# A change to a kernel

A Trainium2 kernel in raw Bass. Each change is traced through the code before it is run; then its result is given, and at the end why.

## The inputs

From the reference program:

~~~python
D_MODEL = 1024
BATCH = 1
SEQ = 256
DEPTH = 2
HEAD_DIM = 64
FOX_HEADS = 4
SB_HEADS = 4
MLA_HEADS = 4
MLA_Q_RANK = 256
MLA_KV_RANK = 128
MLA_NOPE_DIM = 64
MLA_ROPE_DIM = 32
MLA_V_DIM = 128
ROPE_THETA = 10000.0
BLOCK_Q = 128
FOX_W = FOX_HEADS * HEAD_DIM
SB_W = SB_HEADS * HEAD_DIM
MLA_W = MLA_HEADS * MLA_V_DIM
MIX_W = FOX_W + SB_W + MLA_W
IN_SPLITS = (FOX_W, FOX_W, FOX_W, FOX_HEADS, SB_W, SB_W, SB_W, MLA_Q_RANK, MLA_KV_RANK, MLA_ROPE_DIM)
IN_W = sum(IN_SPLITS)
PEER_HEADS = 8
PEER_NKEYS = 128
PEER_EXPERTS = PEER_NKEYS * PEER_NKEYS
PEER_QDIM = 128
PEER_TOPK = 16
TOKEN_CHUNK = 128
PLE_DIM = 256
EPS = 1e-6
kernel_name = "hymba_fox_stickbreak_mla_peer_trunk"
_drawn_inputs = setup_inputs
def setup_inputs(seed: int = 0) -> dict:
    key = jax.random.key(seed)
    ks = jax.random.split(key, 24)
    f32 = jnp.float32
    def normal(k, shape, scale):
        return jax.random.normal(k, shape, f32) * scale
    def gain(k, shape):
        return 1.0 + 0.02 * jax.random.normal(k, shape, f32)
    return {
        "x": normal(ks[0], (BATCH, SEQ, D_MODEL), 1.0),
        "p": normal(ks[1], (DEPTH, BATCH, SEQ, PLE_DIM), 1.0),
        "positions": jnp.broadcast_to(jnp.arange(SEQ, dtype=jnp.int32), (BATCH, SEQ)),
        "norm_mix_g": gain(ks[2], (DEPTH, D_MODEL)),
        "w_in": normal(ks[3], (DEPTH, D_MODEL, IN_W), D_MODEL ** -0.5),
        "b_forget": jax.random.uniform(ks[4], (DEPTH, FOX_HEADS), f32, 1.0, 5.0),
        "mla_q_norm_g": gain(ks[5], (DEPTH, MLA_Q_RANK)),
        "w_uq": normal(ks[6], (DEPTH, MLA_Q_RANK, MLA_HEADS * (MLA_NOPE_DIM + MLA_ROPE_DIM)), MLA_Q_RANK ** -0.5),
        "mla_kv_norm_g": gain(ks[7], (DEPTH, MLA_KV_RANK)),
        "w_ukv": normal(ks[8], (DEPTH, MLA_KV_RANK, MLA_HEADS * (MLA_NOPE_DIM + MLA_V_DIM)), MLA_KV_RANK ** -0.5),
        "mix_out_norm_g": gain(ks[9], (DEPTH, MIX_W)),
        "w_o": normal(ks[10], (DEPTH, MIX_W, D_MODEL), MIX_W ** -0.5),
        "norm_ffn_g": gain(ks[11], (DEPTH, D_MODEL)),
        "peer_w_query": normal(ks[12], (DEPTH, D_MODEL, PEER_HEADS * PEER_QDIM), D_MODEL ** -0.5),
        "peer_sub_keys": normal(ks[13], (DEPTH, PEER_HEADS, 2, PEER_NKEYS, PEER_QDIM // 2), (PEER_QDIM // 2) ** -0.5),
        "peer_u": normal(ks[14], (DEPTH, PEER_EXPERTS, D_MODEL), D_MODEL ** -0.5),
        "peer_v": normal(ks[15], (DEPTH, PEER_EXPERTS, D_MODEL), PEER_HEADS ** -0.5),
        "w_ple": normal(ks[16], (DEPTH, PLE_DIM, D_MODEL), PLE_DIM ** -0.5),
        "ple_norm_g": gain(ks[17], (DEPTH, D_MODEL)),
        "w_ple_gate": normal(ks[18], (DEPTH, D_MODEL, D_MODEL), D_MODEL ** -0.5),
        "final_norm_g": gain(ks[19], (D_MODEL,)),
    }
def setup_inputs(seed=0):
    import zlib
    import numpy as np
    out = dict(_drawn_inputs(seed))
    spreads = {}
    factors = {'mla_q_norm_g': 2.987, 'ple_norm_g': 24.427, 'final_norm_g': 8.086}
    for name, (base, spread) in spreads.items():
        noise = np.random.default_rng([zlib.crc32(name.encode()), seed]).standard_normal(out[name].shape)
        drawn = base * np.exp(spread * noise) if base else spread * noise
        out[name] = __import__('jax').numpy.asarray(drawn.astype(out[name].dtype))
    for name, factor in factors.items():
        out[name] = (out[name] * factor).astype(out[name].dtype)
    return out
~~~

## The kernel

This version passes the check below. Parts that the changes do not touch are left out, as marked.

~~~python
from contextlib import ExitStack
import numpy as np
import concourse.bass as bass
from concourse import mybir
ALU = mybir.AluOpType
ACT = mybir.ActivationFunctionType
AX_X = mybir.AxisListType.X
F32 = mybir.dt.float32
I32 = mybir.dt.int32
U32 = mybir.dt.uint32
P = 128
D = 1024
KT = D // P
SEQ, TILES, DEPTH = 256, 2, 2
STEPS = DEPTH * TILES
HEADS, HD = 4, 64
NOPE, ROPE, VD = 64, 32, 128
QK = NOPE + ROPE
QR, KVR = 256, 128
FOX_SCALE, MLA_SCALE = HD ** -0.5, QK ** -0.5
IN_W = 3 * 256 + 4 + 3 * 256 + QR + KVR + ROPE
EPS = 1e-6
PH, NKEY, TOPK = 8, 128, 16
EXPERTS = NKEY * NKEY
# ... lines 25 to 33 stand in the diff
WHOLE = PAIRS - 2 * TAIL
HALF = ROPE // 2
AHEAD = 5
FIRST = 1
NEAR = 2
TAIL_COLS = D // 4
# ... lines 40 to 44 left out
IN_LOADS = [("in", k) for k in range(KT)]
REST_LOADS = [("out", k) for k in range(OUT_HELD)]
EMBED_LOADS = [("gate", k) for k in range(KT // 2)]
CHUNKS = [[(0, 1), (1, 2), (2, 4), (4, 6), (6, 8)]] + [[(0, 2), (2, 4), (4, 6), (6, 8)]] * (STEPS - 1)
def layer_tile(s):
    return s // TILES, s % TILES
# ... lines 51 to 63 stand in the diff
HELD_SLAB = 3.2
FRONT = [5] + [IN_SLAB] * KT
LEAVE = [2, 2, 3]
EARLY = 2
HOPS = [2, 2, 2, 3, 3, 2, 2, 4, 4, 3, 2.5, 2, 2, 1.5, 1.5]
HOPS_LATE = [3, 3, 3, 3, 3.5, 2, 1.5, 3.5, 3, 2.5, 2, 2, 2, 1.5, 1.5]
# ... lines 70 to 77 left out
def window_turns(w):
    turns = HEAD + LATE_LEAVE + CHOOSE * 3 if w == 0 else embed_turns(w - 1)
    if w == 0:
        return turns + HOPS_LATE + REST + CHOOSE * NEAR + CHOOSE[0:2] * (len(CHUNKS[1]) - NEAR) + [2]
    if w + 1 < STEPS:
        hops = HOPS_LATE if (w + 1) % TILES else HOPS
        return turns + (FRONT + LEAVE if w >= 1 else []) + hops + REST + CHOOSE * len(CHUNKS[w + 1]) + [2]
    return turns + [2, 2, 96]
def gate_heads(s, c):
    if s == 0:
        return slice(*CHUNKS[s][c])
    if s == 1 and c == NEAR - 1:
        return slice(0, CHUNKS[s][c][1])
    if c == len(CHUNKS[s]) - 1:
        return slice(CHUNKS[s][NEAR][0] if s == 1 else 0, PH)
    return None
def gates_until(s, k):
    parts = [(i, gate_heads(i, c)) for i in range(STEPS) for c in range(len(CHUNKS[i]))]
# ... lines 96 to 122 left out
def walk(stream, parts):
# ... lines 124 to 128 left out
    for w in range(STEPS):
        parts["begin"](w)
        turn = Shares(stream, w)
        if w == 0:
            for c in range(1, len(CHUNKS[0])):
# ... lines 134 to 138 left out
        if w + 1 < STEPS:
# ... lines 140 to 143 left out
            for c in range(len(CHUNKS[w + 1])):
# ... lines 145 to 156 left out
def trunk(nc, x, p_t, pos, gains, forget_b, ffn_g, final_g, w_in, w_latent, w_out, w_query, keys,
          rows, w_ple, w_gate, consts, out):
    with ExitStack() as ctx:
        def sb(name, shape, dt=F32):
            return ctx.enter_context(nc.sbuf_tensor(name, shape, dt))
        def sem(name):
            return ctx.enter_context(nc.semaphore(name))
        ring = sb("ring", [P, RING, 2 * D])
        wring = sb("wring", [P, WRING, WSLOT])
        h = sb("h", [P, TILES, D])
# ... lines 167 to 172 left out
        gn = sb("gn", [P, DEPTH, G_W])
        fb = sb("fb", [P, DEPTH, HEADS])
        held = sb("held", [P, HELD, WSLOT])
        held_latent = sb("held_latent", [P, 6 * 256])
        held_keys = sb("held_keys", [P, PH * NKEY])
        lifts = sb("lifts", [P, TILES, D])
        posi = sb("posi", [P, TILES], I32)
# ... lines 180 to 191 stand in the diff
        FT = sb("FT", [P, SEQ])
        peak = sb("peak", [P, 2, HEADS])
        den = sb("den", [P, 2, HEADS])
        ffn_r = sb("ffn_r", [P, 2])
        ssq = sb("ssq", [P, 3])
        inv = sb("inv", [P, 4, 3])
# ... lines 198 to 201 left out
        gate = sb("gate", [P, 2, PAIRS])
# ... lines 203 to 209 left out
        bank = [ctx.enter_context(nc.psum_tensor(f"bank{i}", [P, 512], F32)) for i in range(6)]
# ... lines 211 to 219 left out
        probsT = wa[:, 1024:2048].rearrange("p (t c) -> p t c", t=2)
        soft = wa[:, 0:1024].rearrange("p (t c) -> p t c", t=2)
# ... lines 222 to 235 left out
        qf = wb[:, 1024:1024 + HEADS * QK].rearrange("p (h c) -> p h c", h=HEADS)
        kf = wb[:, 1408:1408 + HEADS * QK].rearrange("p (h c) -> p h c", h=HEADS)
        qTm = y[:, 512:1024].rearrange("p (h c) -> p h c", h=HEADS)
        sin, cos = ang, turns_n
        top_f = top_i[:].bitcast(F32)
        part_f, part_id = (y[:, i * 256:(i + 1) * 256].rearrange("p (h two k) -> p h two k", two=2, h=PH) for i in range(2))
# ... lines 242 to 248 stand in the diff
        h_tail = wa[:, 0:1024].rearrange("p (r n) -> p r n", r=2)
        result_tail = wa[:, 1024:2048].rearrange("p (r n) -> p r n", r=2)
        sig_tail = wb[:, 0:1024].rearrange("p (r n) -> p r n", r=2)
        turned_tail = ((bank[0][:, 0:256], bank[0][:, 256:512]), (bank[1][:, 0:256], acc[:, 0, 0:256]))
        gate_parts = (bank[3], acc[:, 1, :])
        ids_tail = ids[:, 0, 0:2 * TAIL]
        gate_tail = gate[:, 0, 0:2 * TAIL]
# ... lines 256 to 260 left out
        def query_place(g):
            b, col = ((2, 0), (3, 0), (2, 1), (3, 1), (2, 0))[g]
            a, z = CHUNKS[0][g]
            return bank[b][:, col * P:(col + z - a) * P]
        def query_slot(hd, s):
            return PH // 2 + hd % (PH // 2) if s == 0 else hd
        def work_slot(hd, s):
            return (0, 6, 5, 6, 5, 6, 5, 6)[hd] if s == 0 else hd
        def score(hp, s):
            hd, half = divmod(hp, 2)
            b, col = divmod(hd, 4)
# ... lines 272 to 274 left out
        x_in = [sem(f"x_in{t}") for t in range(TILES)]
        consts_in = sem("consts_in")
        small_in = sem("small_in")
        pT_in = [sem(f"pT_in{l}") for l in range(DEPTH)]
# ... lines 279 to 285 left out
        held_in = [sem(f"held_in{i}") for i in range(HELD)]
        lift_read = sem("lift_read")
        lift_made = sem("lift_made")
        lift_copied = sem("lift_copied")
# ... lines 290 to 302 left out
        dve_done = sem("dve_done")
# ... lines 304 to 317 left out
        heads_ready = sem("heads_ready")
# ... lines 319 to 337 left out
        lom_ready = sem("lom_ready")
        rest_ready = sem("rest_ready")
        stick_sum = sem("stick_sum")
        stick_ready = sem("stick_ready")
        attended = sem("attended")
        group_in = sem("group_in")
        group_turned = sem("group_turned")
        group_hT = sem("group_hT")
        out_half = sem("out_half")
        query_half = sem("query_half")
        keys_half = sem("keys_half")
        query_ready = sem("query_ready")
        scores_read = sem("scores_read")
        scale_ready = sem("scale_ready")
        gate_in = sem("gate_in")
        gate_exp = sem("gate_exp")
        gate_half = sem("gate_half")
        sig_ready = sem("sig_ready")
# ... lines 356 to 373 left out
        def out_banks(s):
            b = ((1, 3), (4, 0), (5, 2)) if s == 0 else ((2, 3), (4, 5), (0, 1))
            return [([bank[i] for i in pair], slab) for pair, slab in zip(b, (0, 1, 3))]
        order = weight_order()
        block = ctx.enter_context(nc.Block())
        def wait_products(eng, kind, s, last=KT):
            eng.wait_ge(weight_used, 1 + max(n for n, (a, k, b) in enumerate(order) if (a, b) == (kind, s) and k <= last))
# ... lines 381 to 384 left out
            def next_of(s, n=1):
                seen[s.name] = seen.get(s.name, 0) + n
                eng.wait_ge(s, seen[s.name])
            return next_of
        @block.sync
        def _(sp):
            def load(dst, src, s):
                sp.dma_start(dst, src).then_inc(s, 16)
# ... lines 393 to 402 left out
            source = {
# ... lines 404 to 407 left out
                "gate": lambda l, k: w_gate[l, 2 * k * P:2 * (k + 1) * P, :].rearrange("(a p) n -> p a n", p=P),
                "ple": lambda l, k: w_ple[l].rearrange("(a p) n -> p a n", p=P),
# ... lines 410 to 413 left out
            def load_out(l):
                for k in range(OUT_HELD, KT // 2):
                    load(slab(KT // 2 + k - OUT_HELD), source["out"](l, k), held_in[KT // 2 + k - OUT_HELD])
            def load_p(l):
                load(pT[l], p_t[l * 2 * P:(l + 1) * 2 * P, :].rearrange("(a p) s -> p a s", p=P), pT_in[l])
            for n, (kind, k, s) in enumerate(order):
                if n >= WRING:
                    sp.wait_ge(weight_used, n - WRING + 1)
                l, t = layer_tile(s)
                if n == 0:
                    load(held_latent[:], source["latent"](0, 0), held_latent_in)
                if n == WRING:
# ... lines 426 to 438 stand in the diff
                if (kind, k, s) == ("gate", 2, STEPS - 2):
                    sp.wait_ge(query_ready, len(CHUNKS[0]) + 2 * (STEPS - 1))
                    load_p(1)
                    load(slab(0), source["ple"](l, 0), held_in[0])
                    load(slab(1), source["gate"](l, KEPT), held_in[1])
                src = source[kind](l, k)
                if len(src.shape) == 3:
                    dst = wring[:, n % WRING, :].rearrange("p (a n) -> p a n", a=2)
                else:
                    dst = wring[:, n % WRING, 0:src.shape[1]]
                sp.dma_start(dst, src).then_inc(weight_in[n % WRING], 16)
                if n == WRING - 1:
                    load_out(0)
                    load(xc[:, 0, :], ffn_g[0].partition_broadcast(P), first_gain_in)
            sp.wait_ge(ids_ready, chunks_until(STEPS - 1))
            sp.wait_ge(row_used, (STEPS - 1) * PAIRS + 1)
# ... lines 455 to 457 left out
            for c in range(2):
                sp.wait_ge(result_ready, c + 1)
                sp.dma_start(out[0:P, cols_of(c)], y[:, cols_of(c)]).then_inc(stored, 16)
            sp.wait_ge(tail_result, 1)
            for c in range(2):
                sp.dma_start(out[P + HALF_P:2 * P, cols_of(c)], result_tail[rows_of(c), 1, :]).then_inc(stored, 16)
            sp.wait_ge(stored, 16 * 2 * 3)
        @block.gpsimd
        def _(pool):
            for n in range(STEPS * PAIRS):
                w, k = divmod(n, PAIRS)
                for c, (a, b) in enumerate(CHUNKS[w]):
# ... lines 470 to 484 left out
        def _(pe):
# ... lines 486 to 509 left out
            def begin(w):
# ... lines 511 to 513 left out
                else:
                    next_of(heads_ready, 6)
# ... lines 516 to 537 left out
                    last = pe.matmul(b[3][:, :], hT_s[:, k, :], w[:, 1284:1796], start=a, stop=z, skip_group_check=True)
                return last
            def head_scores(s, qT, kT, width, fox):
                l, t = layer_tile(s)
                for kt in range(t + 1):
                    for hd in range(HEADS):
# ... lines 544 to 554 stand in the diff
                next_of(probs_ready, HEADS)
                for kt in range(t + 1):
                    for hd in range(HEADS):
                        last = pe.transpose(bank[2 + kt][:, hd * P:(hd + 1) * P], src[:, hd, kt * P:(kt + 1) * P], ident)
                last.then_inc(probs_turned, 1)
            def weigh(s, dst, src, v, width):
                l, t = layer_tile(s)
                for hd in range(HEADS):
                    for kt in range(t + 1):
                        last = pe.matmul(dst[:, hd * width:(hd + 1) * width], src[:, kt, hd * P:(hd + 1) * P],
                                         v(kt, hd), start=(kt == 0), stop=(kt == t))
                last.then_inc(attended, 1)
            def front(s, turn):
# ... lines 568 to 575 left out
                for k in range(KT):
# ... lines 577 to 587 left out
                    elif k == KT - 1:
# ... lines 589 to 636 left out
            def project_out(s, k, between=None):
                l, t = layer_tile(s)
                kept = k >= OUT_HELD
                if kept and t == 0:
                    next_of(held_in[KT // 2 + k - OUT_HELD], 16)
                w = held[:, KT // 2 + k - OUT_HELD, :] if kept else weights()
                g = min(k, 2)
                first, stop = k <= 2, k != 2
                for c in range(2):
                    for a in range(2):
                        last = pe.matmul(out_banks(s)[g][0][c][:, :], hT[:, 2 * k + a, :],
                                         w[:, a * D + c * 512:a * D + c * 512 + 512],
                                         start=(first and a == 0), stop=(stop and a == 1), skip_group_check=True)
                    if k == KT // 2 - 1:
                        last.then_inc(out_half, 1)
                    if between and c == 0:
                        between()
                if not kept:
                    release(last)
            def turn_rest():
                next_of(normed)
                for k in range(KT // 2, KT):
                    last = pe.transpose(bank[2][:, k % 4 * P:k % 4 * P + P], y[:, k * P:(k + 1) * P], ident)
                last.then_inc(turned, 1)
            def query_group(g, first=0, end=KT // 2):
                heads = range(*CHUNKS[0][g])
                for k in range(first, end):
                    if g == 0:
# ... lines 665 to 667 left out
                    for a in range(2):
                        for i, hd in enumerate(heads):
                            last = pe.matmul(query_place(g)[:, i * P:(i + 1) * P],
                                             held[:, k, :][:, a * D + hd * P:a * D + (hd + 1) * P], hT[:, 2 * k + a, :],
# ... lines 672 to 675 left out
            def keys_group(g):
                next_of(query_ready)
                if g >= 1:
                    pe.wait_ge(scores_read, g)
                for hd in range(*CHUNKS[0][g]):
                    for half in range(2):
                        b, hp = half * 64, 2 * hd + half
                        last = pe.matmul(score(hp, 0), queryT[b:b + 64, query_slot(hd, 0), :],
                                         held_keys[b:b + 64, hd * P:(hd + 1) * P], start=True, stop=True)
                last.then_inc(keys_half, 1)
            def rest(s, turn):
# ... lines 687 to 693 stand in the diff
                    if s > 0:
                        next_of(cum_copied)
                    next_of(heads_ready, 8)
                if t == 0:
                    next_of(held_latent_in, 16)
                w = held_latent
# ... lines 700 to 710 left out
                head_scores(s, qTf, kTf, HD, True)
# ... lines 712 to 714 left out
                for b, src in ((4, qf), (5, kf)):
                    for hd in range(HEADS):
                        last = pe.transpose(bank[b][0:QK, hd * P:(hd + 1) * P], src[:, hd, :], ident)
                last.then_inc(full_turned, 1)
                turn()
                if s == 0:
                    columns(1, 2)
# ... lines 722 to 728 stand in the diff
                turn_probs(s, fox_s)
                turn()
                if s == 0:
                    columns(2, AHEAD)
                turn()
# ... lines 734 to 740 stand in the diff
                    for later in range(kt + 1, t + 1):
                        last = pe.matmul(bank[2 + kt][:, :], ones, lom[:, later, :], start=False, stop=(later == t))
                last.then_inc(rest_ready, 1)
                head_scores(s, qTm, kTm, QK, False)
                if s == 0:
                    turn_group(0)
                turn()
                turn()
                turn()
# ... lines 750 to 756 stand in the diff
                    turn_group(1)
                next_of(peak_ready)
                turn_probs(s, mla_s)
                if s == 0:
                    turn()
                turn()
# ... lines 763 to 769 stand in the diff
                turn()
                if s > 0:
                    next_of(normed)
                    turn_rows(y)
                turn()
                for k in range(KT // 2):
# ... lines 776 to 805 left out
                for k in range(KT // 2):
# ... lines 807 to 811 left out
                    for half in range(2):
                        for a in range(2):
                            for hd in range(half * PH // 2, (half + 1) * PH // 2):
                                last = pe.matmul(bank[2 + half][:, hd % 4 * P:hd % 4 * P + P],
                                                 w[:, a * D + hd * P:a * D + (hd + 1) * P], hT[:, 2 * k + a, :],
                                                 start=(k == 0 and a == 0 and hd % 4 == 0),
# ... lines 818 to 824 left out
                for hp in range(2 * PH):
                    if hp % PH == 0:
                        next_of(query_ready)
# ... lines 828 to 833 left out
            def products(l, t, w, b):
                for c in range(2):
                    for k in range(2):
                        last = pe.matmul(b[c][:, :], pT[l][:, k, t * P:(t + 1) * P],
                                         w[:, k * D + c * 512:k * D + c * 512 + 512], start=(k == 0), stop=(k == 1))
                return last
            def choose(s, c, turn):
                for i in range(len(CHOOSE)):
                    if (s, c, i) == (0, 2, 0):
                        next_of(latT_ready)
                        next_of(cum_copied)
                    if s == 0 and 1 <= c <= 3:
                        first = 3 if c == 1 else 1
                        if i in (first, first + 1):
# ... lines 848 to 857 stand in the diff
            def sort(s, c, turn):
                for _ in range(2):
                    turn()
            def lift(s):
                l, t = layer_tile(s)
                if l == 0:
# ... lines 864 to 871 left out
                for r in range(2):
                    tokens = slice(t * P + r * HALF_P, t * P + (r + 1) * HALF_P)
                    for k in range(2):
                        for c in range(2):
                            pe.matmul(bank[4 + r][rows_of(c), :], pT[l][:, k, tokens],
                                      held[:, 0, :][:, k * D + c * 512:k * D + c * 512 + 512],
                                      start=(k == 0), stop=(k == 1), skip_group_check=True)
            def embed(s, turn):
                l, t = layer_tile(s)
                for half in range(2):
                    pe.wait_ge(acc_read, 2 * s + half + 1)
                    pe.wait_ge(acc_read_act, 2 * s + half + 1)
                    turn_half(h[:, t, :], half)
                turn()
# ... lines 886 to 891 stand in the diff
                                         w[:, a * D + c * 512:a * D + c * 512 + 512],
                                         start=(k == 0 and a == 0), stop=(k == KT // 2 - 1 and a == 1))
                    return last
                for k in range(KT // 2):
                    if k % (KT // 4) == 0:
                        next_of(hT_ready)
                    kept = l == DEPTH - 1 and k >= KEPT
# ... lines 899 to 901 left out
                    last = gate(0, k, w)
                    if k == KT // 2 - 1:
                        last.then_inc(gate_half, 1)
                    last = gate(1, k, w)
# ... lines 906 to 910 left out
            def tail(row):
# ... lines 912 to 918 left out
                def totals(dst, cols, count):
                    pe.wait_ge(tail_squares, count)
                    for c in range(2):
                        for i, col in enumerate(cols):
                            last = pe.matmul(dst[rows_of(c), :], block_id, ssq[:, col], start=(i == 0), stop=(i == len(cols) - 1),
                                             skip_group_check=True)
                    last.then_inc(tail_total, 1)
                def gates(r, first, end, dst, width, at):
                    for i in range(first, end):
# ... lines 928 to 930 left out
                        w = wring[:, (len(order) - KEPT + slab) % WRING, :] if slab < KEPT else held[:, 1, :]
                        for c in range(2):
                            c0 = a * D + c * HALF_D + at
                            last = pe.matmul(dst[rows_of(c), 0:width],
                                             hT[:, 4 * r + j, c_k * HALF_P:(c_k + 1) * HALF_P], w[:, c0:c0 + width],
# ... lines 936 to 948 left out
                for at, dst in zip((0, TAIL_COLS), gate_parts):
                    gates(1, 0, KT, dst, TAIL_COLS, at)
# ... lines 951 to 955 left out
        def _(act):
            next_of = waiter(act)
            def experts(step, k):
# ... lines 959 to 963 left out
                g = gate[:, step % 2, k:k + 1]
# ... lines 965 to 967 left out
                act.activation(act_w[:, j:j + 1], g, ACT.Copy,
                               scale=gel[:, j:j + 1]).then_inc(weighted, 1)
                act.wait_ge(weighted, n + 1)
                act.activation(diag[:, j, :], block_id, ACT.Copy, scale=act_w[:, j:j + 1]).then_inc(diag_ready, 1)
# ... lines 972 to 976 left out
            def exps(s, src, slot, scale):
                l, t = layer_tile(s)
                next_of(peak_ready)
                for hd in range(HEADS):
                    act.activation(src[:, hd, 0:(t + 1) * P], src[:, hd, 0:(t + 1) * P], ACT.Exp,
                                   bias=peak[:, slot, hd:hd + 1], scale=scale,
                                   accum_out=den[:, slot, hd:hd + 1]).then_inc(probs_ready, 1)
            def copy_probsT(s):
                l, t = layer_tile(s)
                next_of(probs_turned)
                for kt in range(t + 1):
                    act.activation(probsT[:, kt, :], bank[2 + kt][:, :], ACT.Copy).then_inc(probsT_ready, 1)
            def copy_heads(s, groups=2):
                l, t = layer_tile(s)
                here = slice(t * P, (t + 1) * P)
                for b, qT, kT in list(zip(front_banks(s), (qTf, qTs), (kTf, kTs)))[0:groups]:
                    q2 = b[:, 0:256].rearrange("p (g c) -> p g c", g=2)
# ... lines 994 to 1000 stand in the diff
                n = ahead_turn[0]
                ahead_turn[0] += 1
                if n == 1:
                    act.wait_ge(angles_ready, 2)
                    act.activation(sin[:], ang[:], ACT.Sin).then_inc(trig_ready, 1)
# ... lines 1006 to 1008 left out
            def front(s, turn):
                for n in range(len(FRONT)):
                    if s == TILES and n in (4, 8):
                        gate_exps(1, NEAR + n // 4 - 1)
                    turn()
            def leave(s, turn):
# ... lines 1015 to 1018 left out
                elif s == 1:
# ... lines 1020 to 1026 left out
                next_of(act_done)
                if s:
                    act.activation(zf[:, 2, :], zf[:, 2, :], ACT.Ln, bias=1.0).then_inc(forget_ln, 1)
                if s != 1:
                    if s:
                        act.wait_ge(zeroed, 3 + 2 * s)
# ... lines 1033 to 1039 stand in the diff
                turn()
            def rest(s, turn):
                l, t = layer_tile(s)
                here = slice(t * P, (t + 1) * P)
                turn()
                act.wait_ge(latent_done, s + 1)
                if s == 1:
                    act.wait_ge(ids_ready, chunks_until(0))
                next_of(latent_r)
                r = inv[:, 1, 1:2]
# ... lines 1050 to 1056 stand in the diff
                    next_of(rot_left)
                    act.activation(qf[:, :, 0:NOPE], q3[:, :, 0:NOPE], ACT.Copy, scale=inv[:, 1, 0:1]).then_inc(latent_copied, 1)
                turn()
                turn()
                exps(s, fox_s, 0, FOX_SCALE)
                next_of(stick_scored)
                for kt in range(t + 1):
                    act.activation(lom[:, kt, :], bank[kt][:, :], ACT.Abs, scale=FOX_SCALE).then_inc(act_done, 1)
                next_of(act_done, t + 1)
                for kt in range(t + 1):
                    act.activation(lom[:, kt, :], lom[:, kt, :], ACT.Exp, scale=-1.0).then_inc(act_done, 1)
                turn()
                next_of(act_done, t + 1)
                for kt in range(t + 1):
                    act.activation(lom[:, kt, :], lom[:, kt, :], ACT.Ln, bias=1.0).then_inc(soft_ready, 1)
# ... lines 1072 to 1078 stand in the diff
                copy_probsT(s)
                turn()
                turn()
                turn()
                next_of(stick_sum)
                for kt in range(t + 1):
                    act.activation(soft[:, kt, :], logb[:, kt, :], ACT.Exp).then_inc(stick_ready, 1)
# ... lines 1086 to 1093 left out
                for c in range(2) if s else ():
                    next_of(query_half)
                    act.activation(queryT[:, 4 * c:4 * c + 4, :], bank[2 + c][:, :].rearrange("p (h c) -> p h c", h=4),
                                   ACT.Copy).then_inc(query_ready, 1)
                turn()
            def copy_query(g):
                a, z = CHUNKS[0][g]
# ... lines 1101 to 1103 left out
                act.activation(queryT[:, query_slot(a, 0):query_slot(a, 0) + z - a, :],
                               query_place(g).rearrange("p (h c) -> p h c", h=z - a), ACT.Copy).then_inc(query_ready, 1)
            def choose(s, c, turn):
                for i in range(4):
                    if (s, i) == (0, 3) and 2 <= c <= 3:
                        copy_query(c + 1)
                    turn()
# ... lines 1111 to 1123 stand in the diff
                hs = gate_heads(s, c)
                if hs:
                    if (s, c) == (0, 0):
                        next_of(scale_ready)
                    act.activation(best_v[:, hs], best_v[:, hs], ACT.Exp,
                                   scale=ffn_r[:, s % 2:s % 2 + 1]).then_inc(gate_exp, 1)
# ... lines 1130 to 1132 left out
            def begin(w):
# ... lines 1134 to 1144 left out
                for c in range(2):
                    act.activation(h[rows_of(1), (w - 1) % 2, cols_of(c)], acc[rows_of(c), 1, :],
                                   ACT.Copy).then_inc(acc_read_act, 1)
            def embed(s, turn):
# ... lines 1149 to 1153 left out
                for c in range(2):
                    if c == 0 or s >= STEPS - 2:
                        next_of(gate_half)
                    else:
                        wait_products(act, "gate", s)
                    act.activation(gate_s[:, c * 512:(c + 1) * 512], bank[2 + c][:, :], ACT.Sigmoid,
                                   scale=inv[:, 1, 0:1]).then_inc(sig_ready, 1)
            def lift(s):
                if s == STEPS - 1:
                    for r in range(2):
                        act.activation(xc_tail[1][rows_of(r), :], xc[rows_of(1), 1, :], ACT.Copy).then_inc(xc_tail_ready, 1)
            def tail(row):
# ... lines 1166 to 1177 left out
                act.activation(result_tail[:, 0, :], sig_tail[:, 0, :], ACT.Copy, scale=inv[:, 1, 0:1]).then_inc(act_done, 1)
# ... lines 1179 to 1184 left out
        def _(dve):
# ... lines 1186 to 1235 left out
            def peaks(s, dst, slot, scale, fox):
                l, t = layer_tile(s)
                next_of(scored)
                for kt in range(t + 1):
                    src = bank[kt][:, :].rearrange("p (h k) -> p h k", h=HEADS)
                    o = dst[:, :, kt * P:(kt + 1) * P]
                    later = strict.unsqueeze(1).broadcast_to([P, HEADS, P])
                    if fox:
                        link(dve.tensor_tensor(o, src, F8[:, :].unsqueeze(2).broadcast_to([P, HEADS, P]), ALU.add))
                        if kt == t:
                            link(dve.scalar_tensor_tensor(out=o, in0=later, scalar=NEG, in1=o, op0=ALU.mult, op1=ALU.add))
                    elif kt == t:
# ... lines 1248 to 1250 left out
                link(dve.tensor_reduce(peak[:, slot, :], dst[:, :, 0:(t + 1) * P], AX_X, ALU.max))
# ... lines 1252 to 1258 left out
            def normalised(dst, src, slot, width):
                next_of(probs_ready, HEADS)
                link(dve.reciprocal(den[:, slot, :], den[:, slot, :]))
                dve.tensor_tensor(dst, src.rearrange("p (h c) -> p h c", h=HEADS),
                                  den[:, slot, :].unsqueeze(2).broadcast_to([P, HEADS, width]),
                                  ALU.mult).then_inc(group_in, 1)
            def angles():
                link(dve.tensor_copy(posf[:], posi[:]))
                for t in range(TILES):
# ... lines 1268 to 1285 left out
            def front(s, turn):
# ... lines 1287 to 1297 left out
                if s == TILES:
                    for c in range(NEAR, len(CHUNKS[1])):
# ... lines 1300 to 1317 left out
            def leave(s, turn):
# ... lines 1319 to 1321 left out
                elif s == 1:
# ... lines 1323 to 1353 left out
                                  ALU.mult).then_inc(cum_copied, 1)
                next_of(cum_copied)
                turn()
            def stick_heads():
                b = front_banks(0)[1]
                q2 = b[:, 0:256].rearrange("p (g c) -> p g c", g=2)
# ... lines 1360 to 1366 stand in the diff
                dve.scalar_tensor_tensor(out=logf[:, t, :], in0=zf[:, 0, :], scalar=0.0, in1=zf[:, 2, :], op0=ALU.min,
                                         op1=ALU.subtract).then_inc(logf_ready, 1)
            def rest(s, turn):
                l, t = layer_tile(s)
                here = slice(t * P, (t + 1) * P)
                turn()
# ... lines 1373 to 1375 left out
                dve.tensor_scalar(rot[:, 0:HEADS, :], q3[:, :, NOPE:QK], r, None, ALU.mult).then_inc(rot_left, 1)
                next_of(rot_left)
                if s > 0:
                    link(dve.tensor_scalar(qf[:, :, 0:NOPE], q3[:, :, 0:NOPE], r, None, ALU.mult))
# ... lines 1380 to 1388 left out
                dve.tensor_copy(qf[:, :, NOPE:QK], rotated[:, 0:HEADS, :])
                dve.tensor_copy(kf[:, :, NOPE:QK],
# ... lines 1391 to 1397 left out
                for kt in range(t + 1):
                    b = bank[kt][:, :]
                    link(dve.tensor_scalar(logb[:, kt, :], b, FOX_SCALE, 0.0, ALU.mult, ALU.min))
                    link(dve.tensor_tensor(logb[:, kt, :], logb[:, kt, :], lom[:, kt, :], ALU.subtract))
                    link(dve.scalar_tensor_tensor(out=lom[:, kt, :], in0=b, scalar=-FOX_SCALE, in1=logb[:, kt, :],
                                                  op0=ALU.mult, op1=ALU.add))
                    if kt == 0:
# ... lines 1405 to 1413 left out
                normalised(y[:, 0:256].rearrange("p (h c) -> p h c", h=HEADS), bank[4][:, 0:256], 0, HD)
                next_of(rest_ready)
                for kt in range(t + 1):
                    ins = dve.tensor_tensor(logb[:, kt, :], logb[:, kt, :], bank[2 + kt][:, :], ALU.add)
# ... lines 1418 to 1439 left out
                dve.tensor_tensor(y[:, 512:1024].rearrange("p (h c) -> p h c", h=HEADS),
                                  bank[5][:, :].rearrange("p (h c) -> p h c", h=HEADS),
                                  den[:, 1, :].unsqueeze(2).broadcast_to([P, HEADS, VD]), ALU.mult).then_inc(normed, 1)
# ... lines 1443 to 1478 left out
                    turn()
                    if s and i == 0:
                        squares(h[:, t, :], 0, wa[:, 0:D], D)
                    if s and i == 1:
                        scale_rows(s)
            def add_out(s, i):
                l, t = layer_tile(s)
                xs = xc[:, s % 2, :]
                banks, slab = out_banks(s)[i]
                if i < 2:
                    wait_products(dve, "out", s, slab)
                for c in range(2):
                    if i == 2:
                        next_of(out_half)
                    part = h[:, t, c * 512:(c + 1) * 512]
                    ins = dve.scalar_tensor_tensor(out=part, in0=banks[c][:, :], scalar=inv[:, 1, i:i + 1],
                                                   in1=part, op0=ALU.mult, op1=ALU.add)
                    if s and (i, c) == (0, 1):
                        ins.then_inc(gain_room, 1)
                        next_of(gain_room)
# ... lines 1499 to 1537 left out
            def keys_top8(s, c):
                a, z = CHUNKS[s][c]
# ... lines 1540 to 1542 left out
            def keys_next8(s, c):
                def spare(i):
                    return wb[:, (2 * work_slot(i // 2, s) + i % 2) * P:(2 * work_slot(i // 2, s) + i % 2 + 1) * P]
                a, z = CHUNKS[s][c]
# ... lines 1547 to 1555 left out
            def pick(s, c, turn):
                l, t = layer_tile(s)
                h0, n = CHUNKS[s][c][0], CHUNKS[s][c][1] - CHUNKS[s][c][0]
# ... lines 1559 to 1605 left out
                if hs:
# ... lines 1607 to 1610 left out
                    dve.tensor_tensor(gate[:, s % 2].rearrange("p (h k) -> p h k", k=TOPK)[:, hs], best_v[:, hs],
# ... lines 1612 to 1625 left out
            def embed(s, turn):
# ... lines 1627 to 1636 left out
                for c in range(2):
# ... lines 1638 to 1640 left out
                    if l == 0:
                        if c == 0:
                            next_of(lift_copied, 2)
                        made = lifts[:, t, c * 512:(c + 1) * 512]
# ... lines 1645 to 1653 left out
                    if l == DEPTH - 1:
                        squares(part, 1 + c, wa[:, c * 512:(c + 1) * 512], D, 0.5)
            def lift(s):
                if s < STEPS - 1:
                    return
                for r in range(2):
                    for i in range(2):
                        dve.tensor_copy(ids_tail[rows_of(i), r * TAIL:(r + 1) * TAIL],
                                        ids[rows_of(r), 1, WHOLE + i:PAIRS:2]).then_inc(ids_tail_ready, 1)
                        dve.tensor_copy(gate_tail[rows_of(i), r * TAIL:(r + 1) * TAIL],
                                        gate[rows_of(r), 1, WHOLE + i:PAIRS:2]).then_inc(gate_tail_ready, 1)
                for i in range(2):
                    dve.tensor_copy(xc_tail[0][rows_of(i), :], xc[rows_of(0), 1, :]).then_inc(xc_tail_ready, 1)
            def tail(row):
# ... lines 1668 to 1677 left out
                def gains(r):
                    gain = gn[:, 1, G_PLE:G_PLE + KT].rearrange("p (c j) -> p j c", c=2)
                    for half in range(2):
# ... lines 1681 to 1684 left out
                        dst = hT[:, 4 * r + 2 * half:4 * r + 2 * half + 2, :].rearrange("p j (c n) -> p j c n", c=2)
                        dve.tensor_tensor(dst, src, gain[:, js, :].unsqueeze(3).broadcast_to([P, 2, 2, HALF_P]),
# ... lines 1687 to 1739 left out
def kernel(x, p, positions, norm_mix_g, w_in, b_forget, mla_q_norm_g, w_uq, mla_kv_norm_g, w_ukv,
# ... lines 1741 to 1744 left out
    def slabs(g):
        g = np.asarray(g)
        return g.reshape(DEPTH, -1, P)
    gains = np.concatenate([slabs(norm_mix_g), slabs(mla_q_norm_g), slabs(mla_kv_norm_g),
                            slabs(mix_out_norm_g), slabs(ple_norm_g), slabs(norm_ffn_g)], axis=1)
    uq = np.asarray(w_uq).reshape(DEPTH, 2, P, -1).transpose(0, 2, 1, 3).reshape(DEPTH, P, -1)
    arrays = {
        "x": np.asarray(x).reshape(SEQ, D),
        "p_t": np.asarray(p).reshape(DEPTH, SEQ, 256).transpose(0, 2, 1).reshape(DEPTH * 256, SEQ),
        "pos": np.asarray(positions).reshape(TILES, P).T,
# ... lines 1755 to 1762 left out
        "keys": np.asarray(peer_sub_keys).transpose(0, 2, 4, 1, 3).reshape(DEPTH, P, PH * NKEY),
        "rows": np.concatenate([np.asarray(peer_u), np.asarray(peer_v)], axis=2).reshape(DEPTH * EXPERTS, 2 * D),
# ... lines 1765 to 1770 left out
    for name, a in arrays.items():
        a = np.ascontiguousarray(a)
        feed["in_" + name] = a
        aps[name] = nc.dram_tensor("in_" + name, a.shape, mybir.dt.from_np(a.dtype), kind="ExternalInput").ap()
    out = nc.dram_tensor("out", (SEQ, D), F32, kind="ExternalOutput").ap()
    trunk(nc, out=out, **aps)
    result = run(nc, [feed], core_ids=[0])
    return result.results[0]["out"].reshape(1, SEQ, D)
~~~

## The check

Each version is built for the chip and then run in the instruction-level simulator with its race detector on. The run must end, and the outputs must be finite and agree with the reference within bounds. A version can fail by a data race, a semaphore race, a deadlock, NaN or inf, wrong values, a read of memory that it has not written, or a refusal by the build. The simulator fills memory that was never written with NaN and refuses most reads of bytes that still belong to an earlier tile.

## Change 1, to the kernel above

~~~diff
--- before.py
+++ after.py
@@ -25,9 +25,9 @@
 PAIRS = PH * TOPK
 RING = 8
 WRING, WSLOT = 3, 2048
-HELD = KT // 2 + 2
+HELD = KT // 2 + 3
 KEPT = WRING
-OUT_HELD = KT // 2 - 2
+OUT_HELD = KT // 2 - 3
 NEG = -1e30
 CANDIDATES = 4 * TOPK + (TOPK - 4) * 4
 TAIL = 8
@@ -51,13 +51,15 @@
 def chunks_until(s):
     return sum(len(CHUNKS[i]) for i in range(s + 1))
 def weight_order():
-    order = [(kind, k, 0) for kind, k in REST_LOADS] + [("ple", 0, 0)]
+    order = [(kind, k, 0) for kind, k in REST_LOADS]
     for w in range(STEPS):
         if w >= 1:
             order += [(kind, k, w - 1) for kind, k in EMBED_LOADS
                       if w < STEPS - 1 or k < KEPT]
         if w + 1 < STEPS:
             order += [(kind, k, w + 1) for kind, k in (IN_LOADS if w >= 1 else []) + REST_LOADS]
+        if w == 0:
+            order += [("ple", 0, 0)]
     return order
 SLAB = 2.4
 IN_SLAB = 2.0
@@ -180,12 +182,12 @@
         posf = sb("posf", [P, TILES])
         ang = sb("ang", [P, TILES, HALF])
         turns_n = sb("turns_n", [P, TILES, HALF])
-        kTf = sb("kTf", [P, 2, SEQ])
-        kTs = sb("kTs", [P, 2, SEQ])
-        vf = sb("vf", [P, TILES, 256])
-        vs = sb("vs", [P, TILES, 256])
-        kTm = sb("kTm", [P, HEADS, SEQ])
-        vm = sb("vm", [P, TILES, HEADS, VD])
+        kTf0 = sb("kTf0", [P, 2, P])
+        kTs0 = sb("kTs0", [P, 2, P])
+        vf0 = sb("vf0", [P, 256])
+        vs0 = sb("vs0", [P, 256])
+        kTm0 = sb("kTm0", [P, HEADS, P])
+        vm0 = sb("vm0", [P, HEADS, VD])
         zf = sb("zf", [P, 3, HEADS])
         logf = sb("logf", [P, TILES, HEADS])
         F8 = sb("F8", [P, HEADS])
@@ -242,7 +244,13 @@
         part_i = part_f.bitcast(U32)
         best_f, spare_f = (y[:, 256 + i * 128:256 + (i + 1) * 128].rearrange("p (h k) -> p h k", h=PH) for i in range(2))
         best_i = best_f.bitcast(U32)
-        pT = (lifts[:, 1, 0:2 * SEQ].rearrange("p (a s) -> p a s", a=2), kTf[:])
+        pT = tuple(lifts[:, 1, i * 512:(i + 1) * 512].rearrange("p (a s) -> p a s", a=2) for i in range(DEPTH))
+        kTf = (kTf0[:], lifts[:, 0, 0:256].rearrange("p (g c) -> p g c", g=2))
+        kTs = (kTs0[:], lifts[:, 0, 256:512].rearrange("p (g c) -> p g c", g=2))
+        vf = (vf0[:], lifts[:, 0, 512:768])
+        vs = (vs0[:], lifts[:, 0, 768:1024])
+        vm = (vm0[:], lifts[:, 1, 0:512].rearrange("p (h c) -> p h c", h=HEADS))
+        kTm = (kTm0[:], lifts[:, 1, 512:1024].rearrange("p (h c) -> p h c", h=HEADS))
         hT_next = xc[:, 1, :].rearrange("p (k c) -> p k c", k=KT)
         xc_tail = (xc[:, 0, :], lifts[:, 0, :])
         gain_tail = lifts[:, 1, 0:512]
@@ -426,13 +434,15 @@
                     for i in range(KT // 2):
                         load(slab(i), source["query"](0, i), held_in[i])
                     load(held_keys[:], source["keys"](0, 0), held_keys_in)
+                if (kind, k, s) == ("gate", 1, 0):
+                    sp.wait_ge(query_ready, len(CHUNKS[0]) + 1)
                     load_p(0)
                 if (kind, k, s) == ("in", 6, TILES):
                     sp.wait_ge(latent_done, TILES)
                     load(held_latent[:], source["latent"](1, 0), held_latent_in)
+                if (kind, k, s) == ("in", 4, TILES):
+                    load_out(1)
                 if (kind, k, s) == ("out", 0, TILES):
-                    load_out(1)
-                if (kind, k, s) == ("out", 1, TILES):
                     for i in range(KT // 2):
                         load(slab(i), source["query"](1, i), held_in[i])
                     load(held_keys[:], source["keys"](1, 0), held_keys_in)
@@ -544,11 +554,11 @@
                         o = bank[kt][:, hd * P:(hd + 1) * P]
                         keys_at = slice(kt * P, (kt + 1) * P)
                         if fox:
-                            pe.matmul(o, qT[:, hd // 2, hd % 2, :], kT[:, hd // 2, keys_at], start=True, stop=False)
+                            pe.matmul(o, qT[:, hd // 2, hd % 2, :], kT[kt][:, hd // 2, :], start=True, stop=False)
                             last = pe.matmul(o, ident[:, hd:hd + 1].broadcast_to([P, P]), FT[:, keys_at],
                                              start=False, stop=True)
                         else:
-                            last = pe.matmul(o, qT[0:width, hd, :], kT[0:width, hd, keys_at], start=True, stop=True)
+                            last = pe.matmul(o, qT[0:width, hd, :], kT[kt][0:width, hd, :], start=True, stop=True)
                 last.then_inc(scored, 1)
             def turn_probs(s, src):
                 l, t = layer_tile(s)
@@ -687,7 +697,6 @@
                 l, t = layer_tile(s)
                 if s == 1:
                     next_of(heads_ready, 2)
-                    next_of(lift_copied, 2)
                     pe.wait_ge(scores_read, len(CHUNKS[0]))
                 else:
                     next_of(latT_ready)
@@ -722,7 +731,7 @@
                 next_of(peak_ready)
                 for kt in range(t + 1):
                     for pair in range(HEADS // 2):
-                        last = pe.matmul(bank[kt][:, pair * 2 * P:(pair + 1) * 2 * P], kTs[:, pair, kt * P:(kt + 1) * P],
+                        last = pe.matmul(bank[kt][:, pair * 2 * P:(pair + 1) * 2 * P], kTs[kt][:, pair, :],
                                          qTs[:, pair, :, :], start=True, stop=True)
                 last.then_inc(stick_scored, 1)
                 turn()
@@ -734,7 +743,7 @@
                 turn()
                 next_of(probsT_ready, t + 1)
                 next_of(full_ready, 2)
-                weigh(s, bank[4], probsT, lambda kt, hd: vf[:, kt, hd * HD:(hd + 1) * HD], HD)
+                weigh(s, bank[4], probsT, lambda kt, hd: vf[kt][:, hd * HD:(hd + 1) * HD], HD)
                 next_of(lom_ready)
                 for kt in range(t + 1):
                     last = pe.matmul(bank[2 + kt][:, :], tri_gt, lom[:, kt, :], start=True, stop=(kt == t))
@@ -750,7 +759,7 @@
                 if s > 0:
                     turn()
                 next_of(stick_ready, t + 1)
-                weigh(s, bank[4][:, 256:512], soft, lambda kt, hd: vs[:, kt, hd * HD:(hd + 1) * HD], HD)
+                weigh(s, bank[4][:, 256:512], soft, lambda kt, hd: vs[kt][:, hd * HD:(hd + 1) * HD], HD)
                 if s == 0:
                     next_of(group_hT)
                     project_out(s, 0)
@@ -763,7 +772,7 @@
                 next_of(probsT_ready, t + 1)
                 if s == 0:
                     next_of(group_hT)
-                weigh(s, bank[5], probsT, lambda kt, hd: vm[:, kt, hd, :], VD)
+                weigh(s, bank[5], probsT, lambda kt, hd: vm[kt][:, hd, :], VD)
                 if s == 0:
                     project_out(s, 1, turn_rest)
                 turn()
@@ -848,10 +857,10 @@
                             query_group(c + 1, (i - first) * KT // 4, (i - first + 1) * KT // 4)
                     if (s, i) == (0, 4) and 2 <= c <= 3:
                         keys_group(c + 1)
-                    if (s, c, i) == (0, 3, 5):
+                    if (s, c, i) == (1, 0, 3):
                         pe.wait_ge(pT_in[0], 16)
                         products(0, 0, weights(), bank[2:4]).then_inc(lift_made, 1)
-                    if (s, c, i) == (0, 4, 2):
+                    if (s, c, i) == (1, 1, 3):
                         next_of(lift_copied, 2)
                         release(products(0, 1, weights(), bank[2:4]))
                     turn()
@@ -886,6 +895,8 @@
                 if l == DEPTH - 1 and s < STEPS - 1:
                     lift(s)
                     turn()
+                if s == 0:
+                    next_of(lift_copied, 2)
                 def gate(c, k, w):
                     for a in range(2):
                         last = pe.matmul(bank[2 + c][:, :], hT[:, 2 * k + a, :],
@@ -994,7 +1005,7 @@
                     for half in range(2):
                         r = slice(half * HD, (half + 1) * HD)
                         act.activation(qT[r, :, half, :], q2[r, :, :], ACT.Copy).then_inc(heads_ready, 1)
-                    act.activation(kT[:, :, here], b[:, 256:512].rearrange("p (g c) -> p g c", g=2),
+                    act.activation(kT[t], b[:, 256:512].rearrange("p (g c) -> p g c", g=2),
                                    ACT.Copy).then_inc(heads_ready, 1)
             ahead_turn = [0]
             def ahead():
@@ -1033,7 +1044,7 @@
                     copy_heads(s, 2 if s else 1)
                 next_of(latents_left)
                 for dst, b in zip((vf, vs), front_banks(s)[2:]):
-                    act.activation(dst[:, t, :], b[:, 0:256], ACT.Copy).then_inc(heads_ready, 1)
+                    act.activation(dst[t], b[:, 0:256], ACT.Copy).then_inc(heads_ready, 1)
                 if s == 0:
                     act.activation(zf[:, 2, :], zf[:, 2, :], ACT.Ln, bias=1.0).then_inc(forget_ln, 1)
                 turn()
@@ -1050,7 +1061,7 @@
                 for c in range(2):
                     kv = bank[3 + c][:, 0:384].rearrange("p (h c) -> p h c", h=2)
                     act.activation(kf[:, 2 * c:2 * c + 2, 0:NOPE], kv[:, :, 0:NOPE], ACT.Copy, scale=r).then_inc(latent_copied, 1)
-                    act.activation(vm[:, t, 2 * c:2 * c + 2, :], kv[:, :, NOPE:NOPE + VD], ACT.Copy,
+                    act.activation(vm[t][:, 2 * c:2 * c + 2, :], kv[:, :, NOPE:NOPE + VD], ACT.Copy,
                                    scale=r).then_inc(latent_copied, 1)
                 if s == 0:
                     q3 = bank[2][:, 0:384].rearrange("p (h c) -> p h c", h=HEADS)
@@ -1072,7 +1083,7 @@
                 next_of(full_turned)
                 act.activation(qTm[0:QK, :, :], bank[4][0:QK, :].rearrange("p (h c) -> p h c", h=HEADS),
                                ACT.Copy).then_inc(full_ready, 1)
-                act.activation(kTm[0:QK, :, here], bank[5][0:QK, :].rearrange("p (h c) -> p h c", h=HEADS),
+                act.activation(kTm[t][0:QK, :, :], bank[5][0:QK, :].rearrange("p (h c) -> p h c", h=HEADS),
                                ACT.Copy).then_inc(full_ready, 1)
                 turn()
                 turn()
@@ -1111,13 +1122,13 @@
                 gate_exps(s, c)
                 for _ in CHOOSE[4:]:
                     turn()
-                if (s, c) in ((0, 3), (0, 4)):
-                    if c == 3:
+                if s == 1 and c < 2:
+                    if c == 0:
                         next_of(lift_made)
                     else:
                         wait_products(act, "ple", 0)
                     for half in range(2):
-                        act.activation(lifts[:, c - 3, half * 512:(half + 1) * 512], bank[2 + half][:, :],
+                        act.activation(lifts[:, c, half * 512:(half + 1) * 512], bank[2 + half][:, :],
                                        ACT.Copy).then_inc(lift_copied, 1)
             def gate_exps(s, c):
                 next_of(gate_in)
@@ -1360,7 +1371,7 @@
                 for half in range(2):
                     r = slice(half * HD, (half + 1) * HD)
                     dve.tensor_copy(qTs[r, :, half, :], q2[r, :, :]).then_inc(heads_ready, 1)
-                dve.tensor_copy(kTs[:, :, 0:P], b[:, 256:512].rearrange("p (g c) -> p g c", g=2)).then_inc(heads_ready, 1)
+                dve.tensor_copy(kTs[0], b[:, 256:512].rearrange("p (g c) -> p g c", g=2)).then_inc(heads_ready, 1)
             def forgets(s):
                 l, t = layer_tile(s)
                 next_of(forget_ln)
~~~

### Trace

1. The diff, hunk by hunk.
- `HELD` goes from 6 to 7 and `OUT_HELD` from 2 to 1. `REST_LOADS` shrinks to one "out" slab and `load_out` grows to three.
- `weight_order` moves ("ple", 0, 0) behind the step 1 "out" load.
- `kTf`, `kTs`, `vf`, `vs`, `kTm` and `vm` keep only tile 0 in tensors of their own. Tile 1 lives in `lifts`.
- `pT` becomes the two halves of `lifts[:, 1]`.
- On sync, `load_p(0)` moves to ("gate", 1, 0) behind `query_ready`. `load_out(1)` moves to ("in", 4, 2), and the query and keys loads to ("out", 0, 2).
- PE indexes keys and values by tile. Its `lift_copied` wait leaves `rest`, and a new one enters `embed` for s == 0. The products move to choose (1, 0, 3) and (1, 1, 3).
- ACT writes the tile views and makes the `lifts` copies at s == 1, c < 2. DVE `stick_heads` writes `kTs[0]`.

2. Space. `held` gains 2048 × 4 = 8192 bytes per partition. `kTf`, `kTs`, `vf` and `vs` each fall from 2048 to 1024 bytes, and `kTm` and `vm` each from 4096 to 2048. The saving is 4096 + 4096 = 8192 bytes, so the net change is zero.

3. The weight stream. The order is now: n=0 out0/s0, n=1 out0/s1, n=2 ple, n=3..6 gate 0..3/s0, n=7..14 in 0..7/s2, n=15 out0/s2, then the same for the next window, ending in three gates of s=2. PE takes out0 in `project_out(0, 0)`, out0 again in step 1, ple at choose (1, 0, 3), then the gates in `embed(0)`. `walk` handles choose(0, c), then window 0's choose(1, c), before window 1, so the consuming order agrees. At n=2 `load_out(0)` fills slabs 4+1-1=4, 5 and 6, within `HELD` = 7. PE waits on `held_in[4..6]` for k = 1, 2, 3, the same indices.

4. Can sync and PE wait on each other over `load_p(0)`? At n=4 sync needs `weight_used` ≥ 2, which is out0/s1, and then `query_ready` ≥ 6: five groups of step 0 plus the first half of step 1. The ACT copies reach 7 before choose(1, 0). PE waits for `pT_in[0]` only there. Gate 2 at n=5 needs `weight_used` ≥ 3, the ple release, and PE needs no gate before that release. No cycle arises.

5. Does `load_p(0)` overwrite live `vm[1]`, which shares `lifts[:, 1, 0:512]`? Step 1's `weigh(s, bank[5], ...)` precedes the query matmuls on PE. The Trainium skill states for TensorE that matmuls start and complete in program order. `next_of(query_half)` then precedes the sixth `query_ready`, so the bytes are free.

6. The `lifts` copies. ACT writes `lifts[:, 0]` after `lift_made`, by which time PE has finished with `kTf[1]`, `kTs[1]`, `vf[1]` and `vs[1]`. It writes `lifts[:, 1]` after the ple release, which closes the reads of `pT[0]`. PE's `lift_copied` totals are 2 before the second products and 4 before the gates of `embed(0)`, matching two increments per copy. Whether banks 2 and 3 are clear of scores at choose (1, 0) depends on `score`, whose bank line is left out.

7. Reloads of `held`. `load_out(1)` at n=11 needs `weight_used` ≥ 9, so in1/s2 (n=8) has been used, which on PE is after all of step 1's projection. The layer 1 query loads at n=15 need ≥ 13, also after step 1's queries. `load_p(1)` waits for `query_ready` ≥ 5 + 6 = 11, past the last reading of `kTm[1]`. These are ordered.

8. Who tells DVE that the k = 1 projection is finished? In `project_out`, `kept = k >= OUT_HELD`. With `OUT_HELD` = 1, k = 1 is now kept, so `if not kept: release(last)` skips it. `out_half` is incremented only at `k == KT // 2 - 1`, that is k = 3. The printed k = 1 matmuls therefore raise no semaphore of their own.

9. The reader is `add_out(s, i)`. Group i = 1 carries slab 1, and `if i < 2: wait_products(dve, "out", s, slab)` waits for `1 + max(n ...)` over entries of the order with k <= 1. Formerly that maximum named out1. Now ("out", 1, s) is not in the order, and the maximum falls back to out0.
- s=0: the wait is `weight_used` ≥ 1, met by `project_out(0, 0)`.
- s=1: ≥ 2, met by k = 0 of step 1.
- s=2: ≥ 16, met by out0 at n=15.

The i = 0 and i = 1 waits are now the same value.

10. The banks by hand. For s=0 group 1 is banks 4 and 0; for s ≥ 1 it is banks 4 and 5. DVE's `scalar_tensor_tensor(out=part, in0=banks[c][:, :], ...)` reads them while PE's k = 1 matmuls may still be pending.

11. Does another printed edge close it? In step 0, `project_out(s, 1, turn_rest)` calls `between()` after c = 0, so `turned` covers bank 4 at most; bank 0 is written after it. For s ≥ 1, after releasing k = 0, PE goes on to four k = 1 matmuls, while DVE needs only its two i = 0 additions before i = 1. `next_of(out_half)` stands under `if i == 2`, later than the i = 1 reads. `turn()` for a step s > 0 shows no wait on k = 1. The lines around the `add_out` call and the `project_out` loop are left out, but every wait printed inside `add_out` is accounted for.

12. Would the effect be only stale values? The Trainium skill says a TensorE write and a VectorE read of one bank and quadrant must be guarded by semaphore, and that the hardware does not arbitrate. The access is unordered, which the race detector reports before any output comparison.

13. Weighing: the byte budget, stream order and `lifts` reuse hold on the printed lines. The lost k = 1 completion signal is the fault, present at every step and not dependent on a rare schedule. The forecast is a data race on the group 1 output banks between PE and DVE.

Verdict before the run: it fails with a data race (chance of passing: 7 in 100).

### Result

The version failed with a data race.

~~~text
PsumBankConflict: PSUM bank conflict (core 0): DVE READ(bank0) and the earlier PE WRITE(bank0) both use PSUM bank 2, partitions 0-31, and nothing orders them: the earlier instruction is PE instruction #216 and engine DVE is only synchronized with PE instructions through #214.
Prior Instruction I-2505 :  PE Matmult out=[dt.float32@bank0_set:[[512, 128], [1, 512]]] in=[dt.float32@held_set+9728:[[14336, 128], [1, 512]], dt.float32@hT_set+384:[[1024, 128], [1, 128]]] start_tensor_calc=False stop_tensor_calc=True tile_size=(128, 128) tile_position=(0, 0) 
Current Instruction I-10188 : DVE TensorScalarPtr wait:S[dve_done]>=81 out=[dt.float32@h_set+512:[[2048, 128], [1, 512]]] in=[dt.float32@bank0_set:[[512, 128], [1, 512]], dt.float32@inv_set+4:[[12, 128], [1, 1]], dt.float32@h_set+512:[[2048, 128], [1, 512]]] op0=AluOpType.mult reverse0=False op1=AluOpType.add reverse1=False apply_transpose=False is_tensor_scalar_addr=False is_scalar_tensor_tensor=True is_tensor_tensor_scan=False negate_second_output=False  update:S[dve_done]++1
~~~

## Trying a fix

Steps 8 to 11 found this fault. `held_set+9728` is slab 4, a = 1, c = 1, so PE #216 is the k = 1 matmul; `inv_set+4` with `h_set+512` is DVE's step 0 read at i = 1, c = 1, ordered only through #214. A repair can use a k = 1 completion count.

~~~diff
--- before.py
+++ after.py
@@ -353,4 +353,5 @@
         group_hT = sem("group_hT")
         out_half = sem("out_half")
+        out_kept = sem("out_kept")
         query_half = sem("query_half")
         keys_half = sem("keys_half")
@@ -664,4 +665,6 @@
                 if not kept:
                     release(last)
+                elif k == 1:
+                    last.then_inc(out_kept, 1)
             def turn_rest():
                 next_of(normed)
@@ -1497,6 +1500,8 @@
                 xs = xc[:, s % 2, :]
                 banks, slab = out_banks(s)[i]
-                if i < 2:
+                if i == 0:
                     wait_products(dve, "out", s, slab)
+                if i == 1:
+                    next_of(out_kept)
                 for c in range(2):
                     if i == 2:
~~~

The last k = 1 matmul now raises `out_kept` once a step, and DVE waits for that count before either group 1 read, so both banks are covered in every step. One increment meets one wait, and the wait stands where the old out1 wait stood, so a deadlock is unlikely. The risk is a second fault that the first hid: products now use banks 2 and 3 in step 1, and left-out lines may wait on the removed out1 load or use `lifts`. Chance of passing: 80 in 100.

The patched version passed the check.

The pass confirms that a completion count for k = 1 is enough: the moved products, loads and `lifts` views drew no objection. The patched version was not run on a chip. The patch cures the fault, since `out_kept` holds the group 1 reads until all four k = 1 matmuls are complete. It keeps the whole change. Like the old out1 wait, it holds the bank read at c = 0 until the c = 1 matmuls are complete as well, which that read does not itself need. Counting k = 1 in `out_half` was another place, not tried.

## Why change 1 failed

The Trainium skill's PSUM page decides the case: a TensorE write and a VectorE read of one bank and quadrant need a semaphore, and the hardware does not arbitrate, so a chip could collide or read an unfinished sum (not run). In the starting kernel out1 was streamed, and its `release` raised `weight_used`, which `wait_products` in `add_out` awaited.

The trace in hindsight. Steps 8 to 11 decided it, and they hold: no signal for k = 1, a wait fallen back to out0, and `turned` covering bank 4 at most. Recounted, the waits 1, 2 and 16, the stream places n = 0 to 15, `query_ready` 6 and 11, and the 8192-byte balance hold as well. Step 6 left banks 2 and 3 open on the omitted `score` line, and the pass of the patched version shows no fault there. Step 11 relied on omitted lines around the calls. The patched version keeps the `lifts` views, the moved loads and the new stream order. The message shows the race in step 0 alone; for s > 0 it rests on the trace.

To carry over. When a slab moves from a streamed ring to a held buffer, list every wait fed by its release: a maximum over the stream order can silently fall back to an earlier entry, leaving the consumer of those matmuls unordered.
